# A change to a kernel

A Trainium2 kernel in raw Bass. Each change is traced through the code before it is run; then its result is given, and at the end why.

## The inputs

From the reference program:

~~~python
D_MODEL = 1024
BATCH = 1
SEQ = 1024
DEPTH = 1
DEC_BATCH = 8
DEC_SEQ = 4
PAST_LEN = 2048
PAGE_SIZE = 128
D_MIX = D_MODEL
D_A = D_MIX // 2
D_B = D_MIX - D_A
H_A = 4
DV_A = D_A // H_A
DK_A = DV_A // 2
H_B = 4
DH_B = D_B // H_B
CONV_W = 4
CHUNK = 64
Q_BLOCK = 128
PLE_DIM = 256
EPS = 1e-6
D_IN = 4 * D_A + 3 * D_B
SPLITS = [D_A, 2 * D_A, 3 * D_A, 4 * D_A, 4 * D_A + D_B, 4 * D_A + 2 * D_B]
kernel_name = "hymba_diffattn_mlstm_step"
~~~

The reference program's inputs, by name, type and shape:

~~~text
x_prompt: float32 [1, 1024, 1024]
x_sample: float32 [8, 4, 1024]
cache_k: float32 [1, 160, 128, 4, 128]
cache_v: float32 [1, 160, 128, 4, 128]
state_conv: float32 [1, 8, 3, 512]
state_C: float32 [1, 8, 4, 128, 128]
state_n: float32 [1, 8, 4, 128]
state_m: float32 [1, 8, 4]
page_table: int32 [8, 16]
p_prompt: float32 [1, 1, 1024, 256]
p_sample: float32 [1, 8, 4, 256]
norm_pre_g: float32 [1, 1024]
norm_post_g: float32 [1, 1024]
w_in: float32 [1, 1024, 3584]
lam_q1: float32 [1, 64]
lam_k1: float32 [1, 64]
lam_q2: float32 [1, 64]
lam_k2: float32 [1, 64]
attn_norm_g: float32 [1, 512]
conv_w: float32 [1, 4, 512]
conv_b: float32 [1, 512]
w_q_b: float32 [1, 4, 128, 128]
w_k_b: float32 [1, 4, 128, 128]
w_v_b: float32 [1, 4, 128, 128]
w_if: float32 [1, 1536, 8]
b_if: float32 [1, 8]
mlstm_norm_g: float32 [1, 512]
mlstm_skip: float32 [1, 512]
w_out: float32 [1, 1024, 1024]
ple_w: float32 [1, 256, 1024]
ple_gate_w: float32 [1, 1024, 1024]
ple_norm_g: float32 [1, 1024]
~~~

## The kernel

This version passes the check below. Parts that the changes do not touch are left out, as marked.

~~~python
import concourse.bass as bass
from concourse import mybir
from contextlib import ExitStack
F32 = mybir.dt.float32
F32R = mybir.dt.float32r
I32 = mybir.dt.int32
BF16 = mybir.dt.bfloat16
ALU = mybir.AluOpType
ACT = mybir.ActivationFunctionType
AX = mybir.AxisListType
P = 128
D = 1024
H = 4
DH = 128
SEQ = 1024
NSEQ, STEPS = 8, 4
SMP = NSEQ * STEPS
TOK = SEQ + SMP
KC = D // P
NT = 28
CH = SEQ // P
# ... lines 22 to 27 left out
PLE = 256
EPS = 1e-6
# ... lines 30 to 32 left out
KSCALE = DH ** -0.5
QSCALE = 64 ** -0.5
PARAMS = 11
QA, KA, VA, ZA, XB, OB, ZB = (4 * n for n in range(7))
HALF = SEQ // 2
FIRST = HALF + SMP
# ... lines 39 to 44 left out
XT = [(t * P, P) for t in range(CH)] + [(SEQ, SMP)]
HEAD = [0, 1, 2, 3, 8, 4, 5, 6, 7]
# ... lines 47 to 57 left out
TILES = [7, 6, 5, 4, 3, 2, 1, 0]
# ... lines 59 to 62 left out
BATCHES, PACK = 2, 4
# ... lines 64 to 83 left out
    before, now = PARTS[u - 1] if 1 <= u <= UNITS else 0, PARTS[u] if u < UNITS else 0
# ... lines 85 to 92 left out
for pos in range(POSITIONS):
# ... lines 94 to 100 left out
    elif n < len(COST):
        n = KEY_STEPS + (len(COST) - KEY_STEPS) * (pos - first + 1) // (VALUES_END - first + 1)
    elif n < STEPS_OF_DECODE and pos % 2:
        n += 1
    DECODED.append(n)
assert DECODED[-1] == STEPS_OF_DECODE
VALUES_BEFORE = [sum(VALUE_STEP[m] < DECODED[CH + PHASES * u] for m in range(KEY_STEPS)) for u in range(UNITS)]
KORDER = [0, 1, 2, 3, 4, 6, 7, 5]
def at(u, phase):
    return CH + PHASES * u + phase
# ... lines 111 to 117 stand in the diff
    return 0 if i in (4, 6) else 7
def back_bank(i):
    return 1 if 4 <= i < CH - 1 else 6
def back_unit(i):
# ... lines 122 to 132 left out
def program(nc, io):
    ctx = ExitStack()
    with ctx:
# ... lines 136 to 139 left out
        ps = ctx.enter_context(nc.psum_tensor("ps", [P, 8, 512], F32))
        ident = sb("ident", [P, P])
# ... lines 142 to 144 left out
        place_pack = sb("place_pack", [P, BATCHES, P])
        mask_pack = sb("mask_pack", [P, 48])
        small = sb("small", [P, 160])
        sumsq, rstd, mhalf = small[:, 0:9], small[:, 16:25], small[:, 32:33]
# ... lines 149 to 168 left out
        def tok(tile, t0, n, rows=slice(0, P)):
            if t0 >= SEQ:
                return U0[rows, tile, HALF + t0 - SEQ:HALF + t0 - SEQ + n]
            return U0[rows, tile, t0:t0 + n] if t0 < HALF else U1[rows, tile, t0 - HALF:t0 - HALF + n]
        u1_end = (nc.sbuf_base + 31) // 32 * 32
        u1_base = u1_end - NT * HALF * 4
        u0_base = u1_base - NT * FIRST * 4
        top = [u1_end]
        def place(name, shape, dt=F32, offset=None):
            size = 2 if dt == BF16 else 4
            for n in shape[1:]:
                size *= n
            size = (size + 31) // 32 * 32
            if offset is None:
                offset = top[0]
                top[0] += size
            return nc.alloc_sbuf_tensor_at(name, shape, dt, offset=offset)
        Caug = place("Caug", [P, H, DH + 1])
        GT = place("GT", [P, P])
        base = top[0]
# ... lines 189 to 263 left out
        weights_in = top[0]
# ... lines 265 to 268 left out
        top[0] = base + 2 * KC * (FIRST + HALF) * 4
        rest_of_tail = top[0]
        Vr = place("Vr", [P, GROUPS, 512])
        q8 = place("q8", [P, NSEQ, H, 32])
        assert top[0] <= nc.sbuf_usable_end, top[0]
        top[0] = u0_base + XB * FIRST * 4
        vtok = place("vtok", [P, CH, 512])
        AO = place("AO", [P, BATCHES, DH])
        assert top[0] <= u0_base + ZB * FIRST * 4
        pp = place("pp", [P, 2, 2, SEQ], offset=u1_base + XB * HALF * 4)
        ktok = place("ktok", [P, CH, 512], offset=u1_base + XB * HALF * 4)
# ... lines 280 to 287 stand in the diff
        prow = place("prow", [P, PLE])
        pTt = place("pTt", [P, 2, P])
        plew = place("plew", [P, 2, D])
        assert top[0] <= nc.sbuf_usable_end, top[0]
        r0 = place("r0", [P, NT, FIRST], F32R, offset=u0_base)
        r1 = place("r1", [P, NT, HALF], F32R, offset=u1_base)
        def rtok(tile, t0, n):
            if t0 >= SEQ:
                return r0[:, tile, HALF + t0 - SEQ:HALF + t0 - SEQ + n]
            return r0[:, tile, t0:t0 + n] if t0 < HALF else r1[:, tile, t0 - HALF:t0 - HALF + n]
        rows = [place(f"rows{n}", [P, D], offset=u0_base + VA * FIRST * 4 + n * D * 4) for n in range(2)]
# ... lines 299 to 308 left out
        wgate_k = [wgate[k // half_k][:, k % half_k, :] for k in range(KC)]
        wgate_lo_k = [wgate_lo[k // half_k][:, k % half_k, :] for k in range(KC)]
        names = """masks_ready gpre_in sumsq_ready rstd_ready h_ready hT_ready hhi_ready hlo_ready whi_ready wlo_ready
# ... lines 312 to 319 left out
            row_min pexp w_done wT_ready wT_stored pv_ready psq prs on_ready onT_ready a_done wgate_in
            y_ready y_x prow_T prow_stored pw_ready x1T_ready gate_ready gate_sig t_done out_ready
            params_in out_sample out_state mean_ready w_step soft_step hist_in row_sq row_rs
# ... lines 323 to 333 stand in the diff
            for n, name in enumerate(steps.split()):
                signal[name], done[name] = (steps_done, 1), (steps_done, n + 1)
        x_in = [sem("x_in0"), sem("x_in1")]
# ... lines 337 to 342 left out
        row_in = [sem(f"row_in{n}") for n in range(3)]
        row_out = [sem(f"row_out{n}") for n in range(3)]
        pr_in = sem("pr_in")
# ... lines 346 to 356 left out
        def _(sp):
            def put(name, out, in_, **more):
                sp.dma_start(out, in_, **more).then_inc(s[name], 16)
            sp.dma_start(gpre, io["norm_pre_g"][0:1, :].broadcast_to([P, D])).then_inc(s["gpre_in"], 16)
            xs = io["x_sample"].rearrange("b t d -> (b t) d")
            def load_x(o):
                t0, n = XT[HEAD[o]]
                src = io["x_prompt"][0, t0:t0 + n, :] if HEAD[o] < CH else xs
                if o >= 2:
                    sp.wait_ge(s["h_ready"], o - 1)
                sp.dma_start(xrow[0:n, o % 2, :], src).then_inc(x_in[o % 2], 16)
# ... lines 368 to 383 left out
            for n, name in enumerate(("lam_q1", "lam_k1", "lam_q2", "lam_k2")):
                sp.dma_start(lamv[:, 64 * n:64 * n + 64], io[name][0:1, :].broadcast_to([P, 64])).then_inc(s["params_in"], 16)
# ... lines 386 to 396 left out
            sp.wait_ge(*done["lam_ready"])
# ... lines 398 to 408 left out
            sp.wait_ge(*done["s_nout"])
# ... lines 410 to 414 left out
            sp.wait_ge(*done["wg_stored"])
# ... lines 416 to 453 left out
            for pos in range(POSITIONS):
# ... lines 455 to 465 left out
                if turn_at == 0:
                    sp.wait_ge(*done["krow_stored"])
                    put("out_sample", io["k_sample"][0].rearrange("b t h d -> (b t) (h d)"), kS[:, :])
                if turn_at == 1:
                    sp.wait_ge(*done["vrow_stored"])
                    put("out_sample", io["v_sample"][0].rearrange("b t h d -> (b t) (h d)"), vS[:, :])
                if turn_at == 2:
                    sp.wait_ge(*done["last3_stored"])
                    put("out_sample", io["conv_prompt"][0, 0], xbP[:, :])
                if 3 <= turn_at < 3 + NSEQ:
                    b = turn_at - 3
                    sp.wait_ge(*done["xbrow_stored"])
                    put("out_sample", io["conv_sample"][0, b], xbS[STEPS * b + 1:STEPS * b + STEPS, :])
                if turn_at == 12:
                    sp.wait_ge(*done["state_stored"])
# ... lines 481 to 484 left out
                if turn_at == 14:
                    put("out_state", io["m_prompt"][0, 0].rearrange("(h o) -> h o", o=1), mcol[:, CH:CH + 1])
# ... lines 487 to 491 left out
                    sp.wait_ge(s["v_used"], VALUES_BEFORE[u])
                    sp.dma_start(wout[:, 2 * n:2 * n + 2, :], out_w[:, 2 * n:2 * n + 2, :]).then_inc(wout_in[n], 16)
            sp.wait_ge(s["vt_ready"], CH)
# ... lines 495 to 514 stand in the diff
            sp.wait_ge(*done["as_done"])
            gate_w = io["ple_gate_w"][0].rearrange("(k p) n -> p k n", p=P)
            for n in range(2):
# ... lines 518 to 532 stand in the diff
            sp.wait_ge(s["out_state"], 48)
            for n in range(2):
# ... lines 535 to 541 stand in the diff
            nc.gpsimd.memset(ones[:, :], 1.0).then_inc(s["zero_ready"], 1)
            nc.gpsimd.memset(mhalf, -0.5).then_inc(s["zero_ready"], 1)
            nc.gpsimd.memset(eps, EPS).then_inc(s["zero_ready"], 1)
            pool.wait_ge(s["zero_ready"], 4)
            nc.gpsimd.affine_select(out=ident[:, :], in_=ident[:, :], compare_op=ALU.not_equal, fill=1.0, base=0,
                                    pattern=[[-1, P]], channel_multiplier=1).then_inc(*signal["ident_ready"])
            def root(mean, out, wait, count, done):
                rows, cols = out.shape
                pool.wait_ge(*wait)
                nc.gpsimd.tensor_tensor(out, mean, eps[0:rows, :].broadcast_to([rows, cols]), ALU.add
                                        ).then_inc(s["mean_ready"], 1)
                pool.wait_ge(s["mean_ready"], count)
                nc.gpsimd.tensor_tensor(out, out, mhalf[0:rows, :].broadcast_to([rows, cols]), ALU.pow
                                        ).then_inc(*(s[done], 1) if done in s else signal[done])
# ... lines 556 to 559 left out
            nc.gpsimd.memset(place_pack[:, :, :], 0.0).then_inc(s["zero_ready"], 1)
# ... lines 561 to 563 left out
            nc.gpsimd.iota(iot[:, 0:1], pattern=[[0, 1]], base=0, channel_multiplier=1).then_inc(s["iota_ready"], 1)
            nc.gpsimd.iota(iot[:, 4:8], pattern=[[1, STEPS]], base=1, channel_multiplier=0).then_inc(s["iota_ready"], 1)
            nc.gpsimd.iota(iot[:, 8:12], pattern=[[8, PACK]], base=0, channel_multiplier=0).then_inc(s["iota_ready"], 1)
# ... lines 567 to 569 left out
            def own_columns(b, m):
                own = place_pack[:, b, :].rearrange("p (h s) -> p h s", h=H)[:, :, 16 * b:16 * b + 16]
                own = own.rearrange("p h (j t) -> p h j t", j=PACK)
# ... lines 573 to 582 left out
            nc.gpsimd.affine_select(out=seqmask, in_=seqmask, compare_op=ALU.is_ge, fill=0.0,
                                    base=STEPS - 1, pattern=[[STEPS, NSEQ]], channel_multiplier=-1
# ... lines 585 to 589 left out
            nc.gpsimd.affine_select(out=map_scale[:, 0:1], in_=map_scale[:, 0:1], compare_op=ALU.is_ge, fill=0.0,
                                    base=63, pattern=[[0, 1]], channel_multiplier=-1).then_inc(s["masks_ready"], 1)
            nc.gpsimd.affine_select(out=map_scale[:, 1:2], in_=map_scale[:, 1:2], compare_op=ALU.is_ge, fill=0.0,
                                    base=-64, pattern=[[0, 1]], channel_multiplier=1).then_inc(s["masks_ready"], 1)
# ... lines 594 to 596 left out
            pool.wait_ge(*done["lam_ready"])
# ... lines 598 to 607 left out
            def chunk(i):
                hf, t0 = divmod(i, H)
# ... lines 610 to 626 left out
            for m in range(2):
                for j in range(PACK):
                    own = q8[:, :, :, 8 * j + 4 * m:8 * j + 4 * m + 4].rearrange("p (b j) h t -> p b j h t", b=BATCHES)
                    nc.gpsimd.tensor_scalar(own[:, :, j, :, :], new_q[:, :, j, :, :], map_scale[:, m:m + 1], 0.0,
                                            ALU.mult, ALU.add).then_inc(s["q8_ready"], 1)
            pool.wait_ge(s["bo_done"], CH)
            pool.wait_ge(s["C_done"], CH)
            pool.wait_ge(*done["xbrow_ready"])
            nc.gpsimd.memset(mask_w[:, :], 0.0).then_inc(*signal["mask_w_zero"])
            pool.wait_ge(*done["mask_w_zero"])
            nc.gpsimd.affine_select(out=mask_w[:, PART - P:PART], in_=mask_w[:, PART - P:PART], compare_op=ALU.is_ge,
                                    fill=NEG, base=0, pattern=[[-1, P]], channel_multiplier=1
                                    ).then_inc(*signal["mask_w_ready"])
# ... lines 640 to 652 left out
            def heads_root(i):
# ... lines 654 to 659 left out
                nc.gpsimd.tensor_tensor(d2, d2, sq, ALU.add).then_inc(s["den_sq"], 1)
                pool.wait_ge(s["den_sq"], 2 * i + 2)
                nc.gpsimd.tensor_tensor(rs, d2, mhalf.broadcast_to([P, H]), ALU.pow).then_inc(s["prs"], 1)
            for pos in range(POSITIONS):
# ... lines 664 to 666 left out
                for n in range(DECODED[pos - 1] if pos else 0, DECODED[pos]):
                    q = FIRST_VALUES.index(n) if n in FIRST_VALUES else VALUES_AT.get(n - 1, KEY_STEPS) + 4
                    if q < VALUES_BY_SP:
                        value_pages(q)
# ... lines 671 to 679 stand in the diff
                hf, first = h_cols(HEAD[o])
                n = XT[HEAD[o]][1]
                act.wait_ge(s["hT_ready"], o + 1)
                for b in range(2):
# ... lines 684 to 687 left out
            def square_x(o):
                t, n = HEAD[o], XT[HEAD[o]][1]
# ... lines 690 to 692 left out
                nc.scalar.activation(square[0:n, :], xrow[0:n, o % 2, :], ACT.Square, scale=D ** -0.5,
                                     accum_out=sumsq[0:n, t:t + 1]).then_inc(s["sumsq_ready"], 1)
# ... lines 695 to 699 left out
            def evict(e):
# ... lines 701 to 704 left out
                if e == 2 * NT:
                    act.wait_ge(*done["s_bo"])
# ... lines 707 to 733 left out
            def copy(out, in_, name, fn=ACT.Copy, **more):
                nc.scalar.activation(out, in_, fn, **more).then_inc(*(s[name], 1) if name in s else signal[name])
# ... lines 736 to 802 left out
            for h in range(H):
                last = nc.scalar.activation(E[0:SMP, h, 0:DH], nd[0:SMP, h, 0:DH], ACT.Square, scale=DH ** -0.5,
                                            accum_out=ss4[0:SMP, h:h + 1])
# ... lines 806 to 869 left out
            act.wait_ge(*done["state_ready"])
            for b in range(2):
                last = nc.scalar.activation(Caug[:, 2 * b:2 * b + 2, :].rearrange("p h d -> p (h d)"), ps[:, 6 + b, 0:258], ACT.Copy,
                                            scale=KSCALE)
            last.then_inc(*signal["state_stored"])
            act.wait_ge(*done["krow_ready"])
            copy(kS[:, :], ps[0:SMP, 4, :], "krow_stored")
            act.wait_ge(*done["vrow_ready"])
            copy(vS[:, :], ps[0:SMP, 5, :], "vrow_stored")
            act.wait_ge(*done["xbrow_ready"])
            copy(xbS[:, :], ps[0:SMP, 6, :], "xbrow_stored")
            act.wait_ge(*done["last3_ready"])
# ... lines 882 to 892 left out
            def decode(n):
# ... lines 894 to 905 left out
                if n == MERGE_STEP:
                    act.wait_ge(*done["as_T_ready"])
                    nc.scalar.activation(AO[:, 0, :], ps[:, 2, 0:P], ACT.Square, scale=DH ** -0.5, accum_out=ss4[:, 0:1]
                                         ).then_inc(*signal["as_norm"])
                if n == MERGE_STEP + 1:
                    act.wait_ge(*done["as_hrs"])
# ... lines 912 to 920 left out
            def head_exp(u):
                i = u // H
                n, slot = (tile_of(u) + 1) * P, u % (2 * H)
                for m in range(2):
                    act.wait_ge(s["row_min"], 2 * PARTS_BEFORE[u + 1] - 1 + m)
                    row = pp[:, u % 2, m, 0:n]
                    if u >= 2 * H and m == 0:
                        act.wait_ge(s["prs"], i - 1)
                    nc.scalar.activation(row, row, ACT.Exp, bias=st[:, slot, m:m + 1], scale=-1.0,
                                         accum_out=st[:, slot, 2 + m:3 + m]).then_inc(s["pexp"], 1)
# ... lines 931 to 936 left out
            def heads_square(i):
# ... lines 938 to 942 left out
                for h in range(H):
                    nc.scalar.activation(on[:, i % 2, h * P:(h + 1) * P], ps[:, pv_bank(i), h * P:(h + 1) * P], ACT.Square,
                                         scale=(DH * EPS) ** -0.5, accum_out=si[:, i % 2, h:h + 1]).then_inc(s["psq"], 1)
            def attend(u, phase):
# ... lines 947 to 952 left out
                if phase == 2 and u >= 5 and u % H == 1:
                    heads_square(u // H - 1)
                if phase == 2 and two(u):
# ... lines 956 to 965 stand in the diff
                k = KORDER[n]
                act.wait_ge(wout_in[k // 2], 16)
                if n == 0:
# ... lines 969 to 974 left out
                copy(wh_k[k][:, :], wout[:, k, :], "w_hi", scale=ag[:, k:k + 1] if k < H else 1.0)
            for pos in range(POSITIONS):
# ... lines 977 to 980 left out
                if pos in (at(28, 1), at(28, 3)):
                    cat_part((pos - at(28, 1)) // 2)
                if pos in WH_AT:
                    wh_part(WH_AT[pos])
                for n in range(DECODED[pos - 1] if pos else 0, DECODED[pos]):
                    decode(n)
            def x1_part(j):
# ... lines 988 to 1030 stand in the diff
            def store_lo(o):
                hf, first = h_cols(HEAD[o])
                n = XT[HEAD[o]][1]
                dve.wait_ge(s["hhi_ready"], o + 1)
# ... lines 1035 to 1039 left out
            def scale_x(o):
                t, n = HEAD[o], XT[HEAD[o]][1]
# ... lines 1042 to 1084 left out
            nc.vector.tensor_scalar(row_4, lam, 1.0, -0.25, ALU.add, ALU.mult).then_inc(s["lam_sum"], 1)
            dve.wait_ge(s["lam_sum"], 9)
            nc.vector.tensor_scalar(sign, iof[:, 2:3], row_4, 1.0, ALU.mult, ALU.add).then_inc(s["lam_sum"], 1)
# ... lines 1088 to 1090 left out
            nc.vector.scalar_tensor_tensor(out=own_row, in0=rowmask, scalar=iof[:, 1:2], in1=rowmask, op0=ALU.mult,
                                           op1=ALU.add).then_inc(s["lam_sum"], 1)
# ... lines 1093 to 1097 left out
            last.then_inc(*signal["lam_ready"])
# ... lines 1099 to 1103 left out
            nc.vector.tensor_copy(wvT[:, :, :], ps[:, 4, :].rearrange("p (h t) -> p h t", h=H)).then_inc(*signal["wvT_stored"])
# ... lines 1105 to 1110 left out
            last.then_inc(*signal["wg_stored"])
            fill()
            dve.wait_ge(s["u_stored"], 8)
            nc.vector.tensor_copy(xpad[:, :, :, 3:7], tok(slice(XB, XB + H), SEQ, SMP).rearrange("p h (b t) -> p h b t", t=STEPS)
                                  ).then_inc(*signal["xpad_new"])
            dve.wait_ge(*done["hist_stored"])
            dve.wait_ge(*done["xpad_new"])
# ... lines 1118 to 1273 left out
            nc.vector.tensor_tensor(z, z, boS[:, :].rearrange("p (h t) -> p h t", h=H), ALU.mult).then_inc(*signal["s_bo"])
# ... lines 1275 to 1418 left out
            def own_values(b):
                dve.wait_ge(s["v_used"], IN_BATCH * (b + 1))
                dve.wait_ge(s["coef_ready"], b + 1)
                for j in range(PACK):
                    out, own = ps[:, 3, j * DH:(j + 1) * DH], coef[:, PACK * b + j:PACK * b + j + 1]
# ... lines 1424 to 1453 left out
            def head_rows(u, c):
# ... lines 1455 to 1462 left out
                for m in range(2):
# ... lines 1464 to 1467 left out
                    if not last:
                        nc.vector.tensor_scalar(pp[:, u % 2, m, first:first + k], score_part(m, k), -QSCALE, -LOWEST,
                                                ALU.mult, ALU.min, accum_out=least).then_inc(s["row_min"], 1)
# ... lines 1471 to 1475 left out
            def head_weights(u):
# ... lines 1477 to 1483 left out
                nc.vector.scalar_tensor_tensor(out=pp[:, u % 2, 0, 0:n], in0=pp[:, u % 2, 1, 0:n], scalar=ratio,
                                               in1=pp[:, u % 2, 0, 0:n], op0=ALU.mult, op1=ALU.add).then_inc(s["w_done"], 1)
# ... lines 1486 to 1491 left out
            def heads_gate(i):
# ... lines 1493 to 1495 left out
                nc.vector.tensor_tensor(z, z, ps[:, back_bank(i), :].rearrange("p (h t) -> p h t", h=H), ALU.mult
                                        ).then_inc(s["a_done"], 1)
# ... lines 1498 to 1516 left out
            def cat_rest(j):
                t0, n = OT[j]
# ... lines 1519 to 1523 left out
            def weight_rest(n, w, lo, before, scale=None):
                k = KORDER[n]
                dve.wait_ge(s["w_hi"], before + n + 1)
                if scale is not None and k < H:
                    nc.vector.scalar_tensor_tensor(out=lo[k], in0=w[k], scalar=scale[:, k:k + 1],
                                                   in1=wh_k[k][:, :].bitcast(F32), op0=ALU.mult, op1=ALU.subtract
                                                   ).then_inc(s["w_lo"], 1)
                else:
                    low(lo[k], w[k], wh_k[k][:, :]).then_inc(s["w_lo"], 1)
            for pos in range(POSITIONS):
                if pos < CH:
                    values_out(pos)
                else:
                    if pos == CH:
                        dve.wait_ge(*done["mask_w_ready"])
# ... lines 1539 to 1541 left out
                if pos in WL_AT:
                    weight_rest(WL_AT[pos], wout_k, wout_lo_k, 0, ag)
# ... lines 1544 to 1546 left out
            def x1_rest(j):
                t0, n = OT[j]
                dve.wait_ge(s["x1T_hi"], j + 1)
                for b in range(2):
# ... lines 1551 to 1559 stand in the diff
                    dve.wait_ge(s["y_x"], j)
                nc.vector.scalar_tensor_tensor(out=sg[0:n, :], in0=ps[0:n, b:b + 2, :].rearrange("p a b -> p (a b)"),
                                               scalar=rstd[0:n, j:j + 1], in1=gpost[0:n, :], op0=ALU.mult, op1=ALU.mult
                                               ).then_inc(s["row_step"], 1)
                dve.wait_ge(s["row_step"], j + 1)
# ... lines 1565 to 1588 stand in the diff
            def turn_h(o):
                t, n = HEAD[o], XT[HEAD[o]][1]
                pe.wait_ge(s["h_ready"], o + 1)
                if o >= 2:
                    pe.wait_ge(s["hlo_ready"], o - 1)
                for k in range(KC):
                    last = nc.tensor.transpose(ps[:, 4 + 2 * (o % 2) + k // 4, (k % 4) * P:(k % 4) * P + n],
                                               hrow[0:n, o % 2, k * P:(k + 1) * P], ident[0:n, 0:n])
                last.then_inc(s["hT_ready"], 1)
            def mm(out, lhsT, rhs, start=True, stop=True, **more):
                return nc.tensor.matmul(out, lhsT, rhs, start=start, stop=stop, **more)
# ... lines 1600 to 1604 left out
            def piece(p):
                w, part = p // 2, p % 2
# ... lines 1607 to 1620 left out
                for k in ks:
                    w_hi, w_lo = whi[:, w % 2, k, :], wlo[:, w % 3, k, :]
# ... lines 1623 to 1643 left out
            nc.tensor.transpose(ps[:, 4, 0:32], vrow[0:32, :], ident[0:32, 0:32]).then_inc(*signal["vecT_ready"])
# ... lines 1645 to 1661 left out
            pe.wait_ge(*done["wvT_stored"])
# ... lines 1663 to 1674 left out
            pe.wait_ge(*done["wg_stored"])
# ... lines 1676 to 1756 left out
            def chunk(i):
                hf, t0 = i // H, i % H * P
# ... lines 1759 to 1843 left out
            for bank, tile, t0, n, name in ((4, KA, SEQ, SMP, "krow_ready"), (5, VA, SEQ, SMP, "vrow_ready"),
                                            (6, XB, SEQ, SMP, "xbrow_ready"), (7, XB, SEQ - 3, 3, "last3_ready")):
# ... lines 1846 to 1918 left out
            def decode(n):
# ... lines 1920 to 1933 left out
                if n == MERGE_STEP + 1:
                    pe.wait_ge(*done["as_n2"])
                    turn(ps[:, 3, 0:P], AO[:, 1, :], "as_T2")
            def prompt_keys_and_values(t):
                if t < 2:
                    pe.wait_ge(*done[("krow_stored", "vrow_stored")[t]])
                    pe.wait_ge(*done[("xbrow_stored", "last3_stored")[t]])
# ... lines 1941 to 1959 left out
            def head_turn(u, c):
                first, k = part_of(u, c)
                if c == 0:
                    pe.wait_ge(s["w_done"], u + 1)
                    if u >= 5 and u % H == 1 and early(u // H - 1):
                        pe.wait_ge(s["a_done"], u // H)
# ... lines 1966 to 1982 left out
            def heads_back(i):
# ... lines 1984 to 1986 left out
                else:
                    pe.wait_ge(s["a_done"], i)
# ... lines 1989 to 2004 left out
            def by_weights(j, bank, w, fresh, name, parts=range(KC)):
                t0, n = OT[j]
                for part in parts:
                    k = KORDER[part]
                    if fresh is not None:
                        pe.wait_ge(s["w_lo"], fresh + part + 1)
                    hi = rtok(k, t0, n)
                    lo = rtok((ZA, ZB)[k // H] + k % H, t0, n)
                    w_hi, w_lo = wh_k[k][:, :], w[k]
                    for step, (rows_in, weights) in enumerate(((hi, w_hi), (hi, w_lo), (lo, w_hi))):
                        for c in range(2):
                            last = mm(ps[0:n, bank + c, :], rows_in, weights[:, c * 512:(c + 1) * 512],
                                      part == 0 and step == 0, part == KC - 1 and step == 2)
                if parts[-1] == KC - 1:
                    last.then_inc(s[name], 1)
            def project_out(j, parts=range(KC)):
                pe.wait_ge(s["cat_lo"], j + 1)
# ... lines 2022 to 2027 stand in the diff
                        pe.wait_ge(s["row_step"], j - 1)
                by_weights(j, 2 * (j % 2), wout_lo_k, 0 if j == 0 else None, "y_ready", parts)
            for pos in range(POSITIONS):
# ... lines 2031 to 2038 left out
                for n in range(DECODED[pos - 1] if pos else 0, DECODED[pos]):
                    decode(n)
                if pos in OUT_AT:
                    project_out(0, OUT_AT[pos])
# ... lines 2043 to 2089 stand in the diff
        ("v_sample", (1, NSEQ, STEPS, H, DH)), ("conv_sample", (1, NSEQ, 3, H * DH)),
        ("C_sample", (1, NSEQ, H, DH, DH)), ("n_sample", (1, NSEQ, H, DH)), ("m_sample", (1, NSEQ, H))]
def kernel(**inputs):
# ... lines 2093 to 2096 left out
    arrays, io = {}, {}
    for name, a in inputs.items():
        a = np.ascontiguousarray(a)
        arrays[f"in_{name}"] = a
        io[name] = nc.dram_tensor(f"in_{name}", a.shape, mybir.dt.from_np(a.dtype), kind="ExternalInput").ap()
    for name, shape in OUTS:
        io[name] = nc.dram_tensor(f"out_{name}", shape, F32, kind="ExternalOutput").ap()
# ... lines 2104 to 2106 left out
~~~

## The check

Each version is built for the chip and then run in the instruction-level simulator with its race detector on. The run must end, and the outputs must be finite and agree with the reference within bounds. A version can fail by a data race, a semaphore race, a deadlock, NaN or inf, wrong values, a read of memory that it has not written, or a refusal by the build. The simulator fills memory that was never written with NaN and refuses most reads of bytes that still belong to an earlier tile.

## Change 1, to the kernel above

~~~diff
--- before.py
+++ after.py
@@ -111,7 +111,11 @@
 WH_AT = {at(31, 1): 0, at(31, 3): 1, at(32, 0): 2, at(32, 3): 3, at(33, 0): 4, at(34, 0): 5, at(34, 1): 6, at(35, 2): 7}
 WL_AT = {at(31, 3): 0, at(32, 0): 1, at(32, 1): 2, at(33, 0): 3, at(33, 1): 4, at(34, 0): 5, at(34, 1): 6, at(35, 2): 7}
 OUT_AT = {at(32, 3): range(0, 2), at(33, 2): range(2, 5), at(34, 2): range(5, 7), at(35, 2): range(7, 8)}
-OT = [XT[tile] for tile in TILES] + [XT[CH]]
+OWN = 7
+OT = [XT[tile] for tile in TILES]
+OT.insert(OWN, XT[CH])
+GATED = [OWN] + [j for j in range(9) if j != OWN]
+QUARTER = D // 4
 def early(i):
     return i < CH // 2
 def pv_bank(i):
@@ -280,8 +284,12 @@
         wh_k = [place(f"wh{k}", [P, D], F32R, offset=base + (12288 + 4096 * k if k < 5 else (8192, 0, 4096)[k - 5]))
                 for k in range(KC)]
         wout = place("wout", [P, KC, D], offset=weights_in)
-        assert base + KC * D * 4 <= weights_in and weights_in + KC * D * 4 <= rest_of_tail
+        assert base + KC * D * 4 + QUARTER * 4 <= weights_in and weights_in + KC * D * 4 <= rest_of_tail
         top[0] = rest_of_tail
+        own_sg = place("own_sg", [P, QUARTER], offset=u0_base + XB * FIRST * 4 + CH * 512 * 4)
+        own_gple = place("own_gple", [P, QUARTER], offset=base + KC * D * 4)
+        own_sum, own_rstd = small[:, 122:123], small[:, 123:124]
+        same_token = place_pack[:, 0, :]
         sg = place("sg", [P, D])
         junk = place("junk", [P, D], BF16)
         gple = place("gple", [P, D])
@@ -323,11 +331,12 @@
             row_step plew_in gpost_in den_sq w_hi w_lo cat_hi cat_lo x1T_hi x1T_lo""".split()
         s = {n: sem(n) for n in names}
         once = {"pe": """vecT_ready hist_ready nT_ready weights_T folded s_q_proj s_k_proj s_v_proj s_gates s_kvtok s_sqk s_GT
-            s_AB s_inter s_intra s_obT s_nrow s_hT state_ready krow_ready vrow_ready xbrow_ready last3_ready as_T_ready as_T2""",
+            s_AB s_inter s_intra s_obT s_nrow s_hT state_ready krow_ready vrow_ready xbrow_ready last3_ready as_T_ready as_T2
+            own_gate0 own_gate1 own_gate2 own_gate3 own_gate4 own_gate5 own_gate6 own_gate7 own_mean""",
                 "act": """lam_exp vec_ready hist_stored n_stored qkT_stored wqk_stored s_q_stored s_k_stored s_vaug
-            s_E s_nd_scaled s_sq s_nout state_stored krow_stored vrow_stored xbrow_stored last3_stored as_norm as_n2""",
-                "dve": """lam_ready wvT_stored wg_stored xpad_new s_kw s_arg s_W s_nd s_hn s_bo as_done""",
-                "pool": """ident_ready s_rs mask_w_zero mask_w_ready as_hrs"""}
+            s_E s_nd_scaled s_sq s_nout state_stored krow_stored vrow_stored xbrow_stored last3_stored as_norm as_n2 own_sig own_sq""",
+                "dve": """lam_ready wvT_stored wg_stored xpad_new s_kw s_arg s_W s_nd s_hn s_bo as_done same_token own_t own_mean_out own_scaled""",
+                "pool": """ident_ready s_rs mask_w_zero mask_w_ready as_hrs own_rs"""}
         signal, done = {}, {}
         for engine, steps in once.items():
             steps_done = sem(f"{engine}_once")
@@ -495,20 +504,39 @@
             sp.wait_ge(s["v_used"], VALUES_BEFORE[28])
             put("gpost_in", gpost[:, :], io["norm_post_g"][0:1, :].broadcast_to([P, D]))
             pin = io["p_sample"][0].rearrange("b t d -> (b t) d")
-            def y_rows(q):
-                t0, n = OT[q % 9]
-                return io["y_prompt"][0, t0:t0 + n, :] if q % 9 < CH else io["y_sample"].rearrange("b t d -> (b t) d")
+            def out_of(q):
+                return q if q < 9 else GATED[q - 9]
+            def transfers(q):
+                return 4 if q == 9 else 1
+            def moved(q):
+                return 16 * sum(transfers(n) for n in range(q % 3, q + 1, 3))
+            def row_pairs(q, dram):
+                t0, n = OT[out_of(q)]
+                if q == 9:
+                    return [(rows[0][SMP * c:SMP * (c + 1), 0:QUARTER], dram[:, c * QUARTER:(c + 1) * QUARTER])
+                            for c in range(4)]
+                return [(rows[q % 3][0:n, :], dram if n == SMP else dram[t0:t0 + n, :])]
+            ys = io["y_sample"].rearrange("b t d -> (b t) d")
             def load_rows(q):
-                t0, n = OT[q % 9]
-                src = y_rows(q) if q >= 9 else io["x_prompt"][0, t0:t0 + n, :] if q < CH else xs
+                o = out_of(q)
+                own = OT[o][1] == SMP
                 if q >= 3:
-                    sp.wait_ge(row_out[q % 3], 16 * (q // 3))
-                sp.dma_start(rows[q % 3][0:n, :], src).then_inc(row_in[q % 3], 16)
-            def load_p(j):
-                t0, n = OT[j]
-                if j >= 1:
-                    sp.wait_ge(s["prow_T"], j)
-                sp.dma_start(prow[0:n, :], io["p_prompt"][0, 0, t0:t0 + n, :] if j < CH else pin).then_inc(pr_in, 16)
+                    sp.wait_ge(row_out[q % 3], moved(q - 3))
+                if q >= 9:
+                    sp.wait_ge(row_out[o % 3], moved(o))
+                    src = ys if own else io["y_prompt"][0]
+                else:
+                    src = xs if own else io["x_prompt"][0]
+                for row, dram in row_pairs(q, src):
+                    sp.dma_start(row, dram).then_inc(row_in[q % 3], 16)
+            def store_rows(q):
+                for row, dram in row_pairs(q, ys if OT[out_of(q)][1] == SMP else io["y_prompt"][0]):
+                    sp.dma_start(dram, row).then_inc(row_out[q % 3], 16)
+            def load_p(g):
+                t0, n = OT[GATED[g]]
+                if g >= 1:
+                    sp.wait_ge(s["prow_T"], g)
+                sp.dma_start(prow[0:n, :], io["p_prompt"][0, 0, t0:t0 + n, :] if n == P else pin).then_inc(pr_in, 16)
             for q in range(3):
                 load_rows(q)
             sp.wait_ge(s["a_done"], CH)
@@ -518,15 +546,20 @@
                 put("wgate_in", wgate[n][:, :, :], gate_w[:, n * half_k:(n + 1) * half_k, :])
             put("plew_in", plew[:, :, :], io["ple_w"][0].rearrange("(k p) n -> p k n", p=P))
             put("plew_in", gple[:, :], io["ple_norm_g"][0:1, :].broadcast_to([P, D]))
+            for c in range(4):
+                put("plew_in", own_gple[SMP * c:SMP * (c + 1), :],
+                    io["ple_norm_g"][0:1, c * QUARTER:(c + 1) * QUARTER].broadcast_to([SMP, QUARTER]))
             load_p(0)
             for q in range(18):
                 if q < 9:
                     sp.wait_ge(s["y_x"], q + 1)
+                    if q == 8:
+                        load_p(1)
                 else:
-                    if q < 17:
+                    if 9 < q < 17:
                         load_p(q - 8)
                     sp.wait_ge(s["out_ready"], q - 8)
-                sp.dma_start(y_rows(q), rows[q % 3][0:OT[q % 9][1], :]).then_inc(row_out[q % 3], 16)
+                store_rows(q)
                 if 3 <= q + 2 < 18:
                     load_rows(q + 2)
             sp.wait_ge(s["out_sample"], 16 * (NSEQ + 6))
@@ -535,7 +568,7 @@
                 sp.wait_ge(k_out[n], 16 * CH // 2)
             sp.wait_ge(s["out_v_prompt"], 16 * CH)
             for n in range(3):
-                sp.wait_ge(row_out[n], 16 * 6)
+                sp.wait_ge(row_out[n], moved(15 + n))
         @block.gpsimd
         def _(pool):
             nc.gpsimd.memset(ident[:, :], 0.0).then_inc(s["zero_ready"], 1)
@@ -671,9 +704,13 @@
                     if n == MERGE_STEP:
                         root(ss4[:, 0:1], rs4[:, 0:1], done["as_norm"], 11 + CH, "as_hrs")
             means = 11 + CH
-            for q in range(18):
-                j, n = q % 9, OT[q % 9][1]
-                root(sumsq[0:n, j:j + 1], rstd[0:n, j:j + 1], (s["row_sq"], q + 1), means + q + 1, "row_rs")
+            for q in range(9):
+                n = OT[q][1]
+                root(sumsq[0:n, q:q + 1], rstd[0:n, q:q + 1], (s["row_sq"], q + 1), means + q + 1, "row_rs")
+            root(own_sum, own_rstd, done["own_mean_out"], means + 10, "own_rs")
+            for q in range(10, 18):
+                j = GATED[q - 9]
+                root(sumsq[:, j:j + 1], rstd[:, j:j + 1], (s["row_sq"], q), means + q + 1, "row_rs")
         @block.scalar
         def _(act):
             def store_hi(o):
@@ -956,10 +993,10 @@
                     head_exp(u)
             def cat_part(j):
                 t0, n = OT[j]
-                if j < CH:
-                    act.wait_ge(s["a_done"], j + 1)
+                if j == OWN:
+                    act.wait_ge(*done["as_done"])
                 else:
-                    act.wait_ge(*done["as_done"])
+                    act.wait_ge(s["a_done"], min(j + 1, CH))
                 nc.scalar.activation(rtok(slice(0, H), t0, n), tok(slice(ZA, ZA + H), t0, n), ACT.Copy)
                 nc.scalar.activation(rtok(slice(H, 2 * H), t0, n), tok(slice(ZB, ZB + H), t0, n), ACT.Copy).then_inc(s["cat_hi"], 1)
             def wh_part(n):
@@ -988,43 +1025,64 @@
                 t0, n = OT[j]
                 act.wait_ge(s["x1T_ready"], j + 1)
                 for b in range(2):
-                    last = nc.scalar.activation(rtok(slice(4 * b, 4 * b + 4), t0, n),
+                    last = nc.scalar.activation((tok if j == OWN else rtok)(slice(4 * b, 4 * b + 4), t0, n),
                                                 ps[:, 4 + b, :].rearrange("p (k t) -> p k t", k=4)[:, :, 0:n], ACT.Copy)
                 last.then_inc(s["x1T_hi"], 1)
-            def square_rows(q, src):
-                n = OT[q % 9][1]
-                if q >= 1:
-                    act.wait_ge(s["row_sq"], q)
+            def square_rows(j, squared, src):
+                n = OT[j][1]
+                if squared:
+                    act.wait_ge(s["row_sq"], squared)
                 nc.scalar.activation(junk[0:n, :], src, ACT.Square, scale=D ** -0.5,
-                                     accum_out=sumsq[0:n, q % 9:q % 9 + 1]).then_inc(s["row_sq"], 1)
+                                     accum_out=sumsq[0:n, j:j + 1]).then_inc(s["row_sq"], 1)
+            def p_store(g):
+                n = OT[GATED[g]][1]
+                act.wait_ge(s["prow_T"], g + 1)
+                if g >= 1:
+                    act.wait_ge(s["pw_ready"], g)
+                copy(pTt[:, :, 0:n], ps[:, 6, 0:2 * P].rearrange("p (k t) -> p k t", k=2)[:, :, 0:n], "prow_stored")
+            def gate_high(part):
+                if part == 0:
+                    act.wait_ge(s["wgate_in"], 32)
+                copy(wh_k[KORDER[part]][:, :], wgate_k[KORDER[part]], "w_hi")
             for j in range(9):
                 act.wait_ge(s["y_ready"], j + 1)
                 b = 2 * (j % 2)
-                square_rows(j, ps[0:OT[j][1], b:b + 2, :].rearrange("p a b -> p (a b)"))
-                if j + 2 < 9:
+                if j == 8:
+                    gate_high(0)
+                    p_store(0)
+                    gate_high(1)
+                square_rows(j, j, ps[0:OT[j][1], b:b + 2, :].rearrange("p a b -> p (a b)"))
+                if j + 2 < 9 and j + 2 != OWN:
                     cat_part(j + 2)
-                if j == 8:
-                    act.wait_ge(s["wgate_in"], 32)
-                    for k in KORDER:
-                        copy(wh_k[k][:, :], wgate_k[k], "w_hi")
-                x1_part(j)
-            def p_store(j):
-                n = OT[j][1]
-                act.wait_ge(s["prow_T"], j + 1)
-                if j >= 1:
-                    act.wait_ge(s["pw_ready"], j)
-                copy(pTt[:, :, 0:n], ps[:, 6, 0:2 * P].rearrange("p (k t) -> p k t", k=2)[:, :, 0:n], "prow_stored")
-            p_store(0)
-            for j in range(9):
-                n, b = OT[j][1], 2 * ((j + 1) % 2)
-                act.wait_ge(s["gate_ready"], j + 1)
-                if j >= 1:
-                    act.wait_ge(s["out_ready"], j)
-                copy(sg[0:n, :], ps[0:n, b:b + 2, :].rearrange("p a b -> p (a b)"), "gate_sig", ACT.Sigmoid)
-                if j + 1 < 9:
-                    p_store(j + 1)
-                act.wait_ge(s["t_done"], j + 1)
-                square_rows(9 + j, sg[0:n, :])
+                elif j + 2 == OWN:
+                    cat_part(OWN)
+                if j < 8:
+                    x1_part(j)
+            for part in range(2, 4):
+                gate_high(part)
+            act.wait_ge(s["pw_ready"], 1)
+            copy(own_sg[:, :], ps[:, 7, 0:QUARTER], "own_sig", ACT.Sigmoid)
+            p_store(1)
+            gate_high(4)
+            act.wait_ge(*done["own_t"])
+            nc.scalar.activation(junk[:, 0:QUARTER], own_sg[:, :], ACT.Square, scale=D ** -0.5, accum_out=own_sum
+                                 ).then_inc(*signal["own_sq"])
+            for part in range(5, KC):
+                gate_high(part)
+            for i in range(CH):
+                j, b = GATED[i + 1], 2 * ((i + 1) % 2)
+                act.wait_ge(s["gate_ready"], i + 1)
+                if i >= 1:
+                    act.wait_ge(s["out_ready"], i + 1)
+                else:
+                    act.wait_ge(s["y_x"], 9)
+                copy(sg[:, :], ps[:, b:b + 2, :].rearrange("p a b -> p (a b)"), "gate_sig", ACT.Sigmoid)
+                if i == 1:
+                    x1_part(8)
+                if i + 2 < 9:
+                    p_store(i + 2)
+                act.wait_ge(s["t_done"], i + 1)
+                square_rows(j, 9 + i, sg[:, :])
         @block.vector
         def _(dve):
             dve.wait_ge(s["gpre_in"], 16)
@@ -1551,9 +1609,19 @@
                     last = low(rtok(slice((ZA, ZB)[b], (ZA, ZB)[b] + H), t0, n), ps[:, 4 + b, :].rearrange("p (k t) -> p k t", k=4)[:, :, 0:n],
                                rtok(slice(4 * b, 4 * b + 4), t0, n))
                 last.then_inc(s["x1T_lo"], 1)
+            dve.wait_ge(*done["as_T2"])
+            for c in range(4):
+                last = nc.vector.tensor_reduce(same_token[:, SMP * c:SMP * (c + 1)],
+                                               ident[:, :].rearrange("p (q t) -> p t q", q=4), AX.X, ALU.add)
+            last.then_inc(*signal["same_token"])
+            def gate_low(part):
+                dve.wait_ge(*done[f"own_gate{part}"])
+                weight_rest(part, wgate_k, wgate_lo_k, KC)
             for j in range(9):
                 n, b = OT[j][1], 2 * (j % 2)
                 x = rows[j % 3][0:n, :]
+                if j == 8:
+                    gate_low(0)
                 dve.wait_ge(s["row_rs"], j + 1)
                 dve.wait_ge(row_in[j % 3], 16 * (j // 3 + 1))
                 if j >= 1:
@@ -1565,24 +1633,47 @@
                 nc.vector.tensor_tensor(x, x, sg[0:n, :], ALU.add).then_inc(s["y_x"], 1)
                 if j + 2 < 9:
                     cat_rest(j + 2)
-                if j == 8:
-                    for k in range(KC):
-                        weight_rest(k, wgate_k, wgate_lo_k, KC)
-                x1_rest(j)
-            for j in range(9):
-                n, q = OT[j][1], 9 + j
-                x = rows[q % 3][0:n, :]
-                dve.wait_ge(s["plew_in"], 32)
-                dve.wait_ge(s["gate_sig"], j + 1)
-                dve.wait_ge(s["pw_ready"], j + 1)
-                nc.vector.tensor_tensor(sg[0:n, :], sg[0:n, :], ps[0:n, 4:6, :].rearrange("p a b -> p (a b)"), ALU.mult
+                if j < OWN:
+                    x1_rest(j)
+            for part in range(1, 5):
+                gate_low(part)
+            dve.wait_ge(*done["own_sig"])
+            dve.wait_ge(s["pw_ready"], 1)
+            nc.vector.tensor_tensor(own_sg[:, :], own_sg[:, :], ps[:, 7, QUARTER:2 * QUARTER], ALU.mult
+                                    ).then_inc(*signal["own_t"])
+            for part in range(5, KC):
+                gate_low(part)
+            dve.wait_ge(s["plew_in"], 16 * 6)
+            def own_mean():
+                dve.wait_ge(*done["own_mean"])
+                nc.vector.tensor_copy(own_sum, ps[:, 7, 0:1]).then_inc(*signal["own_mean_out"])
+            def own_out():
+                dve.wait_ge(*done["own_rs"])
+                nc.vector.scalar_tensor_tensor(out=own_sg[:, :], in0=own_sg[:, :], scalar=own_rstd, in1=own_gple[:, :],
+                                               op0=ALU.mult, op1=ALU.mult).then_inc(*signal["own_scaled"])
+                dve.wait_ge(*done["own_scaled"])
+                dve.wait_ge(row_in[0], 16 * (3 + 4))
+                x = rows[0][:, 0:QUARTER]
+                nc.vector.tensor_tensor(x, x, own_sg[:, :], ALU.add).then_inc(s["out_ready"], 1)
+            for i in range(CH):
+                j, q = GATED[i + 1], 10 + i
+                x = rows[q % 3][:, :]
+                landed = 16 * (q // 3 + 1) + 48 * (q % 3 == 0)
+                if i == 1:
+                    x1_rest(8)
+                dve.wait_ge(s["gate_sig"], i + 1)
+                dve.wait_ge(s["pw_ready"], i + 2)
+                nc.vector.tensor_tensor(sg[:, :], sg[:, :], ps[:, 4:6, :].rearrange("p a b -> p (a b)"), ALU.mult
                                         ).then_inc(s["t_done"], 1)
-                dve.wait_ge(s["row_rs"], q + 1)
-                nc.vector.scalar_tensor_tensor(out=sg[0:n, :], in0=sg[0:n, :], scalar=rstd[0:n, j:j + 1], in1=gple[0:n, :],
+                if i == 0:
+                    own_mean()
+                    own_out()
+                dve.wait_ge(s["row_rs"], q)
+                nc.vector.scalar_tensor_tensor(out=sg[:, :], in0=sg[:, :], scalar=rstd[:, j:j + 1], in1=gple[:, :],
                                                op0=ALU.mult, op1=ALU.mult).then_inc(s["row_step"], 1)
-                dve.wait_ge(s["row_step"], q + 1)
-                dve.wait_ge(row_in[q % 3], 16 * (q // 3 + 1))
-                nc.vector.tensor_tensor(x, x, sg[0:n, :], ALU.add).then_inc(s["out_ready"], 1)
+                dve.wait_ge(s["row_step"], q)
+                dve.wait_ge(row_in[q % 3], landed)
+                nc.vector.tensor_tensor(x, x, sg[:, :], ALU.add).then_inc(s["out_ready"], 1)
         @block.tensor
         def _(pe):
             pe.wait_ge(*done["ident_ready"])
@@ -2022,6 +2113,8 @@
                 if parts[0] == 0:
                     if j == 0:
                         pe.wait_ge(s["a_done"], CH - 1)
+                    if j == 8:
+                        pe.wait_ge(s["a_done"], CH)
                     if j == 1:
                         pe.wait_ge(*done["as_done"])
                     if j >= 2:
@@ -2043,47 +2136,84 @@
             def turn_x1(j):
                 n = OT[j][1]
                 pe.wait_ge(s["y_x"], j + 1)
-                if j >= 1:
+                if j == 8:
+                    pe.wait_ge(s["t_done"], 1)
+                elif j >= 1:
                     pe.wait_ge(s["x1T_lo"], j)
                 for k in range(KC):
                     last = turn(ps[:, 4 + k // 4, (k % 4) * P:(k % 4) * P + n], rows[j % 3][0:n, k * P:(k + 1) * P])
                 last.then_inc(s["x1T_ready"], 1)
-            def turn_p(j):
-                n = OT[j][1]
-                pe.wait_ge(pr_in, 16 * (j + 1))
-                if j >= 1:
-                    pe.wait_ge(s["prow_stored"], j)
+            def turn_p(g):
+                n = OT[GATED[g]][1]
+                pe.wait_ge(pr_in, 16 * (g + 1))
+                if g >= 1:
+                    pe.wait_ge(s["prow_stored"], g)
                 for k in range(2):
                     last = turn(ps[:, 6, k * P:k * P + n], prow[0:n, k * P:(k + 1) * P])
                 last.then_inc(s["prow_T"], 1)
-            def gate(j):
-                pe.wait_ge(s["x1T_lo"], j + 1)
-                if j < 2:
-                    pe.wait_ge(s["row_step"], 8 + j)
+            def own_gate():
+                pe.wait_ge(s["x1T_hi"], OWN + 1)
+                pe.wait_ge(s["wgate_in"], 32)
+                for part in range(KC):
+                    k = KORDER[part]
+                    for c in range(4):
+                        last = mm(ps[SMP * c:SMP * (c + 1), 7, 0:QUARTER], tok(k, SEQ, SMP),
+                                  wgate_k[k][:, c * QUARTER:(c + 1) * QUARTER], part == 0, part == KC - 1)
+                    last.then_inc(*signal[f"own_gate{part}"])
+            def own_embed():
+                pe.wait_ge(s["prow_stored"], 1)
+                pe.wait_ge(s["plew_in"], 16 * 6)
+                for k in range(2):
+                    for c in range(4):
+                        last = mm(ps[SMP * c:SMP * (c + 1), 7, QUARTER:2 * QUARTER], pTt[:, k, 0:SMP],
+                                  plew[:, k, c * QUARTER:(c + 1) * QUARTER], k == 0, k == 1)
+                last.then_inc(s["pw_ready"], 1)
+            def own_mean():
+                pe.wait_ge(*done["own_sq"])
+                pe.wait_ge(*done["same_token"])
+                mm(ps[:, 7, 0:1], same_token, own_sum).then_inc(*signal["own_mean"])
+            def gate(i):
+                j = GATED[i + 1]
+                pe.wait_ge(s["x1T_lo"], i + 1)
+                if i < 2:
+                    pe.wait_ge(s["row_step"], 8 + i)
                 else:
-                    pe.wait_ge(s["gate_sig"], j - 1)
-                by_weights(j, 2 * ((j + 1) % 2), wgate_lo_k, KC if j == 0 else None, "gate_ready")
-            def embed(j):
-                n = OT[j][1]
-                pe.wait_ge(s["prow_stored"], j + 1)
-                pe.wait_ge(s["plew_in"], 32)
-                if j == 0:
-                    pe.wait_ge(s["x1T_lo"], 9)
+                    pe.wait_ge(s["gate_sig"], i - 1)
+                by_weights(j, 2 * ((i + 1) % 2), wgate_lo_k, KC if i == 0 else None, "gate_ready")
+            def embed(i):
+                pe.wait_ge(s["prow_stored"], i + 2)
+                if i == 0:
+                    pe.wait_ge(s["x1T_hi"], OWN + 1)
+                elif i == 1:
+                    pe.wait_ge(s["x1T_lo"], CH)
                 else:
-                    pe.wait_ge(s["t_done"], j)
+                    pe.wait_ge(s["t_done"], i)
                 for k in range(2):
                     for c in range(2):
-                        last = mm(ps[0:n, 4 + c, :], pTt[:, k, 0:n], plew[:, k, c * 512:(c + 1) * 512], k == 0, k == 1)
+                        last = mm(ps[:, 4 + c, :], pTt[:, k, :], plew[:, k, c * 512:(c + 1) * 512], k == 0, k == 1)
                 last.then_inc(s["pw_ready"], 1)
             pe.wait_ge(s["row_min"], 2 * PARTS_BEFORE[UNITS])
-            for j in range(9):
-                if j + 1 < 9:
-                    project_out(j + 1)
+            for j in range(7):
+                project_out(j + 1)
                 turn_x1(j)
-            for j in range(9):
-                turn_p(j)
-                gate(j)
-                embed(j)
+            project_out(8, range(0, KC // 2))
+            turn_x1(OWN)
+            project_out(8, range(KC // 2, KC))
+            turn_p(0)
+            own_gate()
+            own_embed()
+            turn_p(1)
+            embed(0)
+            gate(0)
+            turn_p(2)
+            own_mean()
+            gate(1)
+            turn_x1(8)
+            embed(1)
+            for i in range(2, CH):
+                turn_p(i + 1)
+                gate(i)
+                embed(i)
 OUTS = [("y_prompt", (1, SEQ, D)), ("y_sample", (NSEQ, STEPS, D)), ("k_prompt", (1, 1, SEQ, H, DH)),
         ("v_prompt", (1, 1, SEQ, H, DH)), ("conv_prompt", (1, 1, 3, H * DH)), ("C_prompt", (1, 1, H, DH, DH)),
         ("n_prompt", (1, 1, H, DH)), ("m_prompt", (1, 1, H)), ("k_sample", (1, NSEQ, STEPS, H, DH)),
~~~

### Trace

1. Hunks in order.
- OT now puts the sample rows at j=7 (OWN) and tile 0 at j=8; GATED=[7,0,1,2,3,4,5,6,8]; QUARTER=256.
- New buffers own_sg, own_gple, own_sum/own_rstd (small 122, 123); same_token reuses place_pack[:,0,:].
- New once-steps on pe, act, dve, pool.
- SP: load_rows, store_rows and load_p rewritten; four transfers at q=9; four own_gple loads; final row_out counts.
- Pool: own root inserted as the tenth.
- ACT: cat_part waits, x1_part, square_rows, gate_high, own_sig, own_sq, second loop of 8.
- DVE: same_token, gate_low, own_mean, own_out, second loop of 8.
- PE: project_out(8) waits a_done 8; turn_x1(8) is deferred; own_gate, own_embed, own_mean use bank 7.

2. Reordered OT: does each cat part wait for its own data? For j=0, `min(j + 1, CH)` is 1; for j=6 it is 7; for j=8 it is 8, tile 0. j=7 waits for as_done. These match TILES and the finish counts. The body of cat_rest is left out. PE's waits for OT[8] include a_done 8.

3. New buffers. own_sg starts 8*512*4=16384 bytes after vtok's base, which is AO's base, and is 1024 bytes, as is AO. AO's last reader is the as_T2 transpose, and project_out and own_gate come later on PE, so the own_sig write follows it. own_gple lies at base+32768, just past wh (12288+5*4096=32768), and the assertion keeps 1024 bytes free there. Who else uses small 122 and 123 is in lines left out. same_token: the reduce over q of ident[p, 32q+t] gives 1 where p%32==t, four times across, so the mean matmul sums the four quarter rows of each token. The DVE wait on as_T2 precedes that write.

4. Counters of the second phase. row_sq is 9 after phase one; ACT i=0 waits for 9 and makes 10; pool q=10 waits for 10. mean_ready: means+1..9, own means+10, then means+11 upward. row_rs: DVE waits for q=10 at i=0, and pool's tenth row_rs is that one. row_step: the tenth increment, wait 10; the last is 17. pw_ready: own_embed gives 1, embed(0) gives 2, DVE i=0 waits for 2. x1T_hi: 8 after j=7, 9 from x1_part(8). x1T_lo: 7 from j<7, then 8 from x1_rest(8); gate(7), on OT[8], waits for 8, and embed(1) waits for 8. row_in[0] at q=9 is 16*(3+4)=112; q=12 gives 16*5+48=128. All close.

5. PSUM. own_gate writes ps[32c:32c+32,7,0:256], one quadrant per c, start at part 0. The Trainium skill's PSUM page makes groups in different quadrants of a bank independent. own_embed starts with start=True in the same quadrants, but own_gate's groups are finished, so cleared bits harm nothing and data stays. ACT reads after pw_ready 1, DVE after own_sig; own_mean writes bank 7 after own_sq, which waits for own_t. No overlap. Partitions 96 and up are a legal column tile. Banks 4 and 5: embed(0) waits for x1T_hi 8; turn_x1(8) waits for t_done 1; embed(1) waits for x1T_lo 8. Banks 2 and 3: gate(0) needs row_step 8, the release of y 7. Banks 0 and 1: gate(1) needs row_step 9. Closed.

6. Is there a cycle? DVE j=8 waits for own_gate0 before y_x 9; PE reaches own_gate after project_out(8) and turn_p(0), whose load_p(0) is issued before the q loop. ACT j=8 gives w_hi 9 and prow_stored 1 without needing y_x 9. turn_x1(8) needs y_x 9 and t_done 1; t_done 1 needs gate_sig 1 (y_x 9) and pw_ready 2. ACT i=1 needs out_ready 2, which comes from DVE i=0. DVE i=1 waits for x1T_hi 9, from ACT i=1 after gate_ready 2. No cycle.

7. The row buffers: who still reads rows[q%3] when SP refills it? load_rows(9) at q=7 refills rows[0], whose reader turn_x1(6) is covered, because DVE did x1_rest(6) (x1T_hi 7) before y_x 8. load_rows(10) at q=8 refills rows[1]; turn_x1(7) precedes the second half of project_out(8), so y_ready 9 and then y_x 9 follow it. Both close.

8. load_rows(11) at q=9 refills rows[2]. Its waits are `sp.wait_ge(row_out[q % 3], moved(q - 3))`, that is row_out[2]>=moved(8)=48, the store of row 8; `row_out[o % 3]` with o=GATED[2]=1, row_out[1]>=16, long met; and before them out_ready>=1. The other reader of rows[2] is turn_x1(8): `rows[j % 3]` with j=8 is rows[2]. On PE the order is own_mean, gate(1), turn_x1(8).

9. Does out_ready 1 imply that turn_x1(8) is done? out_ready 1 comes from own_out at DVE i=0. It needs own_mean from PE, own_rs and row_in[0] 112. own_mean is ahead of gate(1) and turn_x1(8), so it says nothing about them. DVE's x1_rest(8), which would prove the transposes done through x1T_hi 9, is at i=1, after out_ready 1. row_out[2]>=48 proves only that the store has read the buffer. SP waits for neither x1T_ready nor x1T_hi.

10. Timing. After own_mean, PE runs gate(1): 8 parts * 3 * 2 = 48 matmuls of 512 columns, near 10 us by the skill's 216 ns gap, before it reads rows[2]. Meanwhile own_rs, own_out, the small store and then the load of 11 need only a few microseconds. The DMA write of 128x1024 fp32 into rows[2] has no edge to the transposes' read, and probably lands before it, giving tile 0 another tile's rows. In the old order all nine turn_x1 came before the first gate, so the first out_ready covered them; deferring turn_x1(8) lost that.

11. Remaining: out_ready for later rows, moved(15..17) = 16*9 for n=0 and 16*6 for n=1 and 2, agree with the transfers issued. load_p(1) at q=8 waits for prow_T 1. These close.

12. Weighing: counters and PSUM appear consistent and no deadlock is seen. The unordered DMA write of rows[2] against PE's read in turn_x1(8) exists on every schedule, and the race detector should report it before the wrong values are compared. The forecast is a data race in SBUF.

Verdict before the run: it fails with a data race (chance of passing: 5 in 100).

### Result

The version deadlocked.

~~~text
DeadlockException: Deadlock detected!
simulate(): machine quiescent with 19 timeline(s) still parked — deadlock:
  core 0 I-14082: parked on SemWait { wait: SyncWait { sync_type: semaphore, id: 255, ant_name: Some("pr_in"), wait_mode: sem_ge_imm, wait_value: Some(48), wait_reg: None }, receive_overhead_ns: 12 }
  core 0 I-3142: parked on SemWait { wait: SyncWait { sync_type: semaphore, id: 202, ant_name: Some("out_ready"), wait_mode: sem_ge_imm, wait_value: Some(1), wait_reg: None }, receive_overhead_ns: 0 }
  core 0 I-4529: parked on SemWait { wait: SyncWait { sync_type: semaphore, id: 224, ant_name: Some("dve_once"), wait_mode: sem_ge_imm, wait_value: Some(14), wait_reg: None }, receive_overhead_ns: 35 }
[cut]
~~~

## Trying a fix

The message is cut; three printed waits close a ring. `pr_in` 48 is PE's `turn_p(2)`. `out_ready` 1 is SP at q=9. `dve_once` 14 is `own_mean_out` (`as_done` is 11), which pool awaits for `own_rs`. PE runs `turn_p(2)` before `own_mean()`, so pool and DVE's `own_out` cannot reach `out_ready` 1; SP issues `load_p(2)` only at q=10. The line `if 9 < q < 17:` with `load_p(q - 8)` set it off; step 6 missed it. A repair must issue `load_p(2)` before that wait. Moving `own_mean()` ahead is insufficient: `turn_x1(8)` also follows `turn_p(2)`, and step 9's unordered refill of `rows[2]` needs SP to wait for it at q=9. Hence loads move one turn earlier and `load_rows(11)` waits for `x1T_ready` 9.

~~~diff
--- before.py
+++ after.py
@@ -525,4 +525,6 @@
                 if q >= 9:
                     sp.wait_ge(row_out[o % 3], moved(o))
+                    if q == 11:
+                        sp.wait_ge(s["x1T_ready"], 9)
                     src = ys if own else io["y_prompt"][0]
                 else:
@@ -557,6 +559,6 @@
                         load_p(1)
                 else:
-                    if 9 < q < 17:
-                        load_p(q - 8)
+                    if q < 16:
+                        load_p(q - 7)
                     sp.wait_ge(s["out_ready"], q - 8)
                 store_rows(q)
~~~

At q=9, `load_p(2)` needs only `prow_T` 2, from `turn_p(1)`, and `turn_p(2)` can run before SP waits for `out_ready`. Turns q=9 to 15 issue loads 2 to 8, so the count stays nine. `turn_x1(8)` needs `t_done` 1, `y_x` 9 and `gate(1)`, none behind the new SP wait. Remaining risk: a further race in the second phase, which never ran, or an overlap in left-out lines such as columns 122 and 123. Chance of passing: 80 in 100.

The patched version passed the check.

The pass confirms that no wait of the patched version hangs in the simulator; it was not run on a chip. The patch cures the cycle. No run tested the `x1T_ready` hunk alone. The earlier loads put no new dependency before the stores from q=10 to 15: `load_p(q - 7)` waits for `prow_T` q-7, and `out_ready` q-8 already rests on it, because ACT's `square_rows` for that row follows `p_store(q - 8)`. The forecast's "which never ran" is false: PE, parked at `turn_p(2)`, was already past `embed(0)` and `gate(0)`. The ring also holds DVE's wait for `own_mean`, which is read from the code and not printed. The line `if 9 < q < 17:` did not set the ring off: `load_p(2)` stood at q=10 before the change too, and what is new is that `out_ready` 1 rests on `own_mean()`, which PE runs after `turn_p(2)`. Nor must a repair issue `load_p(2)` earlier: by the code, moving `own_mean()` ahead of `turn_p(2)` opens this ring, and moving `turn_x1(8)` ahead with it leaves room for the SP wait (not run).

## Why change 1 failed

The rule comes from the code: each queue takes its waits in order, so a load queued behind a wait cannot feed the work that the wait depends on. Before the change `out_ready` 1 needed `turn_p(0)`, whose load preceded the loop, and, through ACT's `p_store(1)`, `turn_p(1)`, whose load at q=9 stood before the wait. The Trainium skill's hang-debugging page names an unsatisfiable set of semaphore waits as a cause of hangs, so a chip would hang too (not run).

The trace in hindsight. Step 6 asked "Is there a cycle?" and closed with "No cycle". It traced `turn_p(0)` but not the `pr_in` wait of `turn_p(2)`, which stands between `gate(0)` and `own_mean()`. Step 11 checked only `load_p(1)`. Listing the `load_p` calls by q against the `turn_p` waits would have given 32 against 48, with `out_ready` 1 in between.

Steps 8 and 9 found a real missing order, the refill of `rows[2]` for q=11, and the patched version supplies it. The failing run never reached that load, because it follows `out_ready` 1. So step 12's "exists on every schedule" is false, and its "no deadlock is seen" led to the wrong forecast.

To carry over. When a change reorders the consumers on one engine, or the loads that feed them, tabulate each load's semaphore total beside the waits that the loading queue must pass first, and check that none of them depends on work queued behind the consumer's wait.
